# A change to a kernel

A Trainium2 kernel in Tile. Each change is traced through the code before it is run; then its result is given, and at the end why.

## The inputs

From the reference program:

~~~python
D_MODEL = 1024
BATCH = 1
SEQ = 512
DEPTH = 2
GRID_W = 64
CTX_LEN = 256
EPS = 1e-6
FOURIER_HEADS = 4
FOURIER_HEAD_DIM = D_MODEL // 8
FOURIER_WIDTH = FOURIER_HEADS * FOURIER_HEAD_DIM
HEAD_DIM = 64
N_Q_HEADS = (D_MODEL // 2) // HEAD_DIM
N_KV_HEADS = 2
GQA_GROUP = N_Q_HEADS // N_KV_HEADS
ATTN_WIDTH = N_Q_HEADS * HEAD_DIM
KV_WIDTH = N_KV_HEADS * HEAD_DIM
Q_END = FOURIER_WIDTH + ATTN_WIDTH
IN_WIDTH = Q_END + 2 * KV_WIDTH
MIX_WIDTH = FOURIER_WIDTH + ATTN_WIDTH
WINDOW = 128
BLOCK = 128
ROPE_THETA = 10000.0
POOL_WINDOWS = (2, 4, 8, 16)
POOL_GROUP = D_MODEL // len(POOL_WINDOWS)
FFN_HIDDEN = ((-(-8 * D_MODEL // 3)) + 255) // 256 * 256
N_EVEN = (DEPTH + 1) // 2
N_ODD = DEPTH // 2
kernel_name = "hybrid_fourier_window_pool_dit"
_drawn_inputs = setup_inputs
def setup_inputs(seed: int = 0) -> dict:
    key = jax.random.key(seed)
    ks = jax.random.split(key, 18)
    f32 = jnp.float32
    def nrm(k, shape, s=1.0):
        return s * jax.random.normal(k, shape, f32)
    return {
        'x': nrm(ks[0], (BATCH, SEQ, D_MODEL)),
        'c': nrm(ks[1], (BATCH, D_MODEL)),
        'ctx': nrm(ks[2], (BATCH, CTX_LEN, D_MODEL)),
        'c_ctx': nrm(ks[3], (D_MODEL,)),
        'ada_w': nrm(ks[4], (DEPTH, D_MODEL, 6 * D_MODEL), 0.5 * D_MODEL ** -0.5),
        'ada_b': nrm(ks[5], (DEPTH, 6 * D_MODEL), 0.02),
        'norm_mix_g': 1.0 + nrm(ks[6], (DEPTH, D_MODEL), 0.05),
        'norm_ffn_g': 1.0 + nrm(ks[7], (DEPTH, D_MODEL), 0.05),
        'mix_in_w': nrm(ks[8], (N_EVEN, D_MODEL, IN_WIDTH), D_MODEL ** -0.5),
        'mix_out_w': nrm(ks[9], (N_EVEN, MIX_WIDTH, D_MODEL), MIX_WIDTH ** -0.5),
        'attn_sink': nrm(ks[10], (N_EVEN, N_Q_HEADS), 0.5),
        'pool_w': nrm(ks[11], (N_ODD, len(POOL_WINDOWS), POOL_GROUP, POOL_GROUP), POOL_GROUP ** -0.5),
        'pool_scale': 1.0 + nrm(ks[12], (N_ODD, D_MODEL), 0.1),
        'ffn_w1': nrm(ks[13], (DEPTH, D_MODEL, FFN_HIDDEN), D_MODEL ** -0.5),
        'ffn_w3': nrm(ks[14], (DEPTH, D_MODEL, FFN_HIDDEN), D_MODEL ** -0.5),
        'ffn_w2': nrm(ks[15], (DEPTH, FFN_HIDDEN, D_MODEL), FFN_HIDDEN ** -0.5),
        'final_g': 1.0 + nrm(ks[16], (D_MODEL,), 0.05),
    }
def setup_inputs(seed=0):
    import zlib
    import numpy as np
    out = dict(_drawn_inputs(seed))
    spreads = {}
    factors = {'ctx': 3.798, 'norm_mix_g': 3.625, 'norm_ffn_g': 2.669, 'attn_sink': 8.0}
    for name, (base, spread) in spreads.items():
        noise = np.random.default_rng([zlib.crc32(name.encode()), seed]).standard_normal(out[name].shape)
        drawn = base * np.exp(spread * noise) if base else spread * noise
        out[name] = __import__('jax').numpy.asarray(drawn.astype(out[name].dtype))
    for name, factor in factors.items():
        out[name] = (out[name] * factor).astype(out[name].dtype)
    return out
~~~

## The kernel

This version passes the check below. Parts that the changes do not touch are left out, as marked.

~~~python
from contextlib import ExitStack
import concourse.bass as bass
import concourse.tile as tile
from concourse import mybir
from concourse.masks import make_identity
from concourse._compat import with_exitstack
F32 = mybir.dt.float32
F32R = mybir.dt.float32r
BF16 = mybir.dt.bfloat16
AF = mybir.ActivationFunctionType
ALU = mybir.AluOpType
AX = mybir.AxisListType
PSUM = bass.MemoryType.PSUM
P = 128
T = 512
L = 256
KT = 8
D = 1024
NHID = 22
GROUPS = [(0, 8), (8, 8), (16, 6)]
QUARTERED = (frozenset(range(6, NHID)), frozenset(range(4, NHID)))
NA = 16
EPS = 1e-6
WINS = (2, 4, 8, 16)
NEG = -1e38
# ... lines 26 to 50 left out
):
    nc = tc.nc
    cp = ctx.enter_context(tc.tile_pool(name="cp", bufs=1))
    wp_ = ctx.enter_context(tc.tile_pool(name="wp", bufs=3))
    pb = ctx.enter_context(tc.tile_pool(name="pb", bufs=2))
    mm = ctx.enter_context(tc.tile_pool(name="mm", bufs=3, space=PSUM))
    fl = ctx.enter_context(tc.tile_pool(name="fl", bufs=1, space=PSUM))
    wide = ExitStack()
    ss = wide.enter_context(tc.tile_pool(name="ss", bufs=2, space=PSUM))
    def act(out, in_, func=AF.Copy, **kw):
        return nc.scalar.activation(out=out, in_=in_, func=func, **kw)
    DVE, ACT, PE = mybir.EngineType.DVE, mybir.EngineType.Activation, mybir.EngineType.PE
    def last(engine):
        return next(q for q in reversed(nc.cur_bb.bb.instructions) if q.engine == engine)
    def pinned(engine, f, *a):
        with tc.issue_after(last(engine)):
            f(*a)
    def f32(ap):
        return ap.bitcast(F32)
    def big(name):
        return pb.tile([P, 4, T], F32R, tag="b8", bufs=4, name=name)
    def pick(pool, tag):
        return pb if tag == "tmp" else pool
    cond_sb = cp.tile([P, KT, 2], F32, name="cond_sb")
    nc.sync.dma_start(out=cond_sb, in_=cond)
    h = cp.tile([P, KT, T], F32, name="h")
    for i, j in ((0, 2), (2, 4), (4, 6), (6, 8)):
        nc.sync.dma_start(out=h[:, i:j, :], in_=xT[:, i:j, :])
    adaB_sb = cp.tile([P, 2, 48], F32, name="adaB_sb")
    g_sb = cp.tile([P, 6, KT], F32, name="g_sb")
    sink_sb = cp.tile([P, 8], F32, name="sink_sb")
    ones = cp.tile([P, P], F32, name="ones")
    nc.vector.memset(ones, 1.0)
    eps = cp.tile([P, 1], F32, name="eps")
    nc.vector.memset(eps, EPS)
    ident = cp.tile([P, P], F32, name="ident")
    make_identity(nc, ident)
    identb = cp.tile([P, P], BF16, name="identb")
    nc.vector.tensor_copy(identb, ident)
    mask_f = wp_.tile([P, 2, P], F32, tag="whi", bufs=3, name="mask_f")
    nc.vector.memset(mask_f, 0.0)
    nc.gpsimd.affine_select(out=mask_f[:, 0, :], in_=mask_f[:, 0, :], pattern=[[1, P]],
                            compare_op=ALU.is_ge, fill=NEG, base=0, channel_multiplier=-1)
    nc.gpsimd.affine_select(out=mask_f[:, 1, :], in_=mask_f[:, 1, :], pattern=[[-1, P]],
                            compare_op=ALU.is_ge, fill=NEG, base=0, channel_multiplier=1)
    mask = cp.tile([P, 2, P], BF16, name="mask")
    nc.vector.tensor_copy(mask, mask_f)
    nsink = cp.tile([P, 8], F32, name="nsink")
    condB = cp.tile([P, D], F32, name="condB")
    def raw_tile(n, name):
        return wp_.tile([P, n], F32, tag="raw", bufs=4, name=name)
    alt = {"pool": None}
    class Stream:
        def __init__(self, units, LD=4, LS=2):
            self.units, self.LD, self.LS, self.raw, self.ready, self.used = units, LD, LS, [], [], 0
            self.whole, self.slots = {i for i, u in enumerate(units) if len(u) > 2}, 0
        def load(self, n):
            while len(self.raw) < min(n, len(self.units)):
                src, m = self.units[len(self.raw)][:2]
                self.raw.append(raw_tile(m, "w_r"))
                nc.sync.dma_start(out=self.raw[-1], in_=src)
        def fill(self, used):
            while len(self.ready) < min(used + self.LS, len(self.units)):
                k = len(self.ready)
                if k in self.whole:
                    break
                self.load(k + 1)
                self.ready.append(self.split(self.raw[k]))
            self.load(used + self.LD)
        def split(self, src):
            n = src.shape[-1]
            hi, lo = self.slots_for(n)
            act(hi, src)
            nc.vector.tensor_tensor(lo, src, f32(hi), op=ALU.subtract)
            return hi, lo
        def slots_for(self, n):
            pool, t = (wp_, "") if alt["pool"] is None or self.slots % 2 == 0 else (alt["pool"], "2")
            self.slots += 1
            return [pool.tile([P, n], F32R, tag=w + t, bufs=3, name=m) for w, m in (("whi", "w_h"), ("wlo", "w_l"))]
        def take(self, n):
            k = len(self.ready)
            self.load(k + n)
            self.ready += [None] * n
            return self.raw[k:k + n]
        def skip(self, n):
            self.used += n
            self.load(self.used + self.LD)
        def get(self):
            self.used += 1
            self.fill(self.used)
            return self.ready[self.used - 1]
        def peek(self, n):
            self.load(self.used + n + 1)
            return self.raw[self.used + n]
    def passes(acc, w, m, start, stop, shared=False):
        (wh, wl), (mh, ml) = w, m
        nc.tensor.matmul(acc, wh, mh, start=start, stop=False, skip_group_check=shared)
        nc.tensor.matmul(acc, wl, mh, start=False, stop=False, skip_group_check=shared)
        nc.tensor.matmul(acc, wh, ml, start=False, stop=stop, skip_group_check=shared)
    def ada_load(src, alloc):
        units = []
        for u in range(4):
            units.append(alloc())
            nc.sync.dma_start(out=units[-1], in_=src[:, 2 * u:2 * u + 2, :].rearrange("p k c -> p (k c)"))
        return units
    def ada_cols(rows, ps2, nt, ncond):
        for t in range(nt):
            nc.tensor.transpose(ps2[:, t * P:(t + 1) * P], rows[:, t * P:(t + 1) * P], ident)
        red = cp.tile([P, nt, ncond], F32, tag=f"adared{nt}", bufs=2, name="red")
        v = ps2.rearrange("p (t g c) -> p t c g", t=nt, g=4, c=32)[:, :, 0:ncond, :]
        nc.vector.tensor_reduce(out=red, in_=v, op=ALU.add, axis=AX.X)
        return red
    ada = [cp.tile([P, 48], F32, name=f"ada{l}") for l in range(2)]
    class AdaCols:
        def __init__(self, blocks):
            self.tasks = [(l, t) for l, t0 in blocks for t in range(t0, t0 + 8)]
            self.raw, self.done, self.alone = [], 0, False
        def load(self, n):
            while len(self.raw) < min(n, len(self.tasks)):
                l, t = self.tasks[len(self.raw)]
                self.raw.append(pf.tile([P, 1024], F32, tag="adar", bufs=1, name="ada_r") if self.alone
                                else raw_tile(1024, "ada_r"))
                nc.sync.dma_start(out=self.raw[-1], in_=adaR[48 * l + t])
        def step(self, ahead=1):
            if self.done == len(self.tasks):
                return
            self.load(self.done + 1)
            (l, t), r = self.tasks[self.done], self.raw[self.done]
            nc.vector.scalar_tensor_tensor(out=r, in0=r, scalar=1.0, in1=condB, op0=ALU.mult, op1=ALU.mult,
                                           accum_out=ada[l][:, t:t + 1])
            self.done += 1
            if t % 8 == 7:
                c = slice(t - 7, t + 1)
                nc.vector.tensor_tensor(ada[l][:, c], ada[l][:, c], adaB_sb[:, l, c], op=ALU.add)
            self.load(self.done + ahead)
    class Norm:
        def __init__(self, pool, n, warm_at=1, sq=("tmp", 8, "tmp", 8), eng=None, direct=1, pool_at=()):
            self.pool_at = pool_at
            self.pool, self.n, self.warm_at, self.sq, self.eng = pool, n, warm_at, sq, eng
            self.nacc, self.parts = KT - direct, []
        def add(self, kt, src):
            sq, n = self.sq, self.n
            tag, bufs = sq[:2] if kt else sq[2:]
            s = pick(self.pool, tag).tile([P, n], F32, tag=tag, bufs=bufs, name="sq")
            if kt in self.pool_at:
                nc.gpsimd.tensor_tensor(s, src, src, op=ALU.mult)
            else:
                act(s, src, AF.Square)
            if kt == self.warm_at:
                warm = cp.tile([P, 1], F32, tag="warm", bufs=2, name="warm")
                act(warm, s[:, 0:1], AF.Sqrt)
            if kt == 0 or kt >= self.nacc:
                self.parts.append(s)
            else:
                (self.eng or nc.vector).tensor_tensor(self.parts[0], self.parts[0], s, op=ALU.add)
        def rstd_cols(self, ps=None):
            if ps is None:
                ps = mm.tile([P, 512], F32, tag="mm", name="nrm_ps")
            nb = self.n // P
            for m, src_ in enumerate(self.parts):
                for b in range(nb):
                    nc.tensor.matmul(ps[:, b:b + 1], src_[:, b * P:(b + 1) * P], ones[:, 0:1],
                                     start=(m == 0 and b == 0), stop=(m == len(self.parts) - 1 and b == nb - 1))
            std = cp.tile([P, nb], F32, tag="stdc", bufs=2, name="std")
            act(std, ps[:, 0:nb], AF.Sqrt, scale=1.0 / D, bias=eps)
            rs = cp.tile([P, nb], F32, tag="stdc", bufs=2, name="rs")
            nc.vector.reciprocal(out=rs, in_=std)
            return rs
        def rstd_short(self):
            rs = self.rstd_cols()
            bc = mm.tile([P, 512], F32, tag="mm", name="bc_ps")
            for b in range(self.n // P):
                nc.tensor.matmul(bc[:, b * P:(b + 1) * P], rs[:, b:b + 1].broadcast_to([P, P]), ident, start=True,
                                 stop=True)
            return bc
        def rstd(self, evac=False, banks=None):
            n, nb = self.n, self.n // P
            R = 32 * nb
            ps = banks[0] if banks else mm.tile([P, 512], F32, tag="mm", name="nrm_ps")
# ... lines 230 to 234 left out
            std = cp.tile([P, P], F32, tag="std", bufs=2, name="std")
            act(std[:R], ps[:R, 0:P], AF.Sqrt, scale=1.0 / D, bias=eps[:R])
            rs = cp.tile([P, P], F32, tag="std", bufs=2, name="rs")
            nc.vector.reciprocal(out=rs[:R], in_=std[:R])
            bc = banks[1] if banks else mm.tile([P, 512], F32, tag="mm", name="bc_ps")
# ... lines 240 to 244 left out
            rstd = self.pool.tile([P, n], F32, tag="Uh" if n == T else "gr", bufs=1, name="rstd")
            act(rstd, bc[:, :n])
            return rstd
    class Lead:
        def __init__(self, l, A, alloc, wb):
            self.l, self.A, self.alloc, self.hs = l, A, alloc, []
            self.wb = [wb[:, 0:P], wb[:, P:2 * P]]
        def shift(self, m, raw):
            for k in range(KT):
                b, r = ada[self.l][:, 24 + k:25 + k], raw[:, k * P:(k + 1) * P]
                if k == 0:
                    nc.vector.tensor_scalar_mul(self.wb[m], r, b)
                else:
                    nc.vector.scalar_tensor_tensor(out=self.wb[m], in0=r, scalar=b, in1=self.wb[m], op0=ALU.mult,
                                                   op1=ALU.add)
        def add(self, kt):
            hi, lo = self.alloc(kt, 0), self.alloc(kt, 1)
            scaled(h[:, kt, :], self.A[:, kt:kt + 1], hi, lo)
            self.hs.append((hi, lo))
        def product(self):
# ... lines 265 to 267 left out
            self.hp = ss.tile([P, 1024], F32, tag="s", name="h_ps")
# ... lines 269 to 273 left out
            ps = mm.tile([P, 512], F32, tag="mm", name="sh_ps")
            for m in range(2):
                nc.tensor.matmul(ps[:, m:m + 1], self.wb[m], ones[:, 0:1], start=True, stop=True)
            b = cp.tile([P, 2], F32, tag="lb", bufs=1, name="lb")
            act(b, ps[:, 0:2])
            self.b = b
        def result(self, rstd, sf):
            rb = sf("rb")
            act(rb, rstd)
            z1 = sf("z1")
            nc.vector.tensor_tensor(z1, self.hp[:, 0:512], rb, op=ALU.mult)
            si = sf("si")
            act(si, z1, AF.Silu, bias=self.b[:, 0:1])
            z3 = sf("z3")
            nc.vector.tensor_tensor(z3, self.hp[:, 512:1024], rb, op=ALU.mult)
            av = sf("av")
            nc.vector.scalar_tensor_tensor(out=av, in0=z3, scalar=self.b[:, 1:2], in1=si, op0=ALU.add, op1=ALU.mult)
            return av
    def scaled(h_, a, hi, lo):
        act(hi, h_, scale=a)
        nc.vector.scalar_tensor_tensor(out=lo, in0=h_, scalar=a, in1=f32(hi), op0=ALU.mult, op1=ALU.subtract)
    def norm_apply(pool, src, n, rstd, A, B, hi, lo, late=None, u=None):
        if u is None:
            u = pb.tile([P, n], F32, tag="tmp", bufs=8, name="nrm_u")
        nc.vector.scalar_tensor_tensor(out=u, in0=src, scalar=A, in1=rstd, op0=ALU.mult, op1=ALU.mult)
        act(hi, u, AF.Identity, bias=B)
        if late:
            late()
        def low():
            nc.vector.scalar_tensor_tensor(out=lo, in0=u, scalar=B, in1=f32(hi), op0=ALU.add, op1=ALU.subtract)
        if late is None:
            low()
        return low
    def scale_cols(l, t0, gi, name):
        a = cp.tile([P, KT], F32, name=name)
        nc.vector.scalar_tensor_tensor(out=a, in0=ada[l][:, t0:t0 + KT], scalar=1.0, in1=g_sb[:, gi, :],
                                       op0=ALU.add, op1=ALU.mult)
        return a
    def ffn_units(l):
        u = []
        for gi, (j0, nj) in enumerate(GROUPS):
            for j in range(j0, j0 + nj):
                whole = (True,) if j in QUARTERED[l] else ()
                u += [(w1[l, j], 1024) + whole, (w3[l, j], 1024) + whole]
            u += [(w2a[l, gi, dt] if gi < 2 else w2b[l, dt], nj * P) for dt in range(KT)]
        return u
    def wo_unit(dt, half):
        return wo[dt][:, half * 512:half * 512 + 512], 512
    ws = Stream([(wf[i], 1024) for i in range(4)] + [wo_unit(dt, half) for half in range(2) for dt in range(KT)]
                + ffn_units(0) + [(wp[0], 1024), (wp[1], 1024)] + ffn_units(1))
    with ExitStack() as es:
        pa = es.enter_context(tc.tile_pool(name="pa", bufs=1))
        pt = es.enter_context(tc.tile_pool(name="pt", bufs=2))
        def sl(name, n=512, dt=F32, tag="tmp", bufs=8):
            return pick(pt, tag).tile([P, n], dt, tag=tag, bufs=bufs, name=name)
        condS = sl("condS", n=256, tag="gr", bufs=1).rearrange("p (k c) -> p k c", k=KT)
        nc.vector.memset(condS, 0.0)
        act(condS[:, :, 0:2], cond_sb, AF.Silu)
        warm = cp.tile([P, 1], F32, tag="warm", bufs=2, name="warm")
        act(warm, condS[:, 0, 0:1], AF.Sqrt, scale=0.0)
        nx = Norm(pt, T, warm_at=None, direct=3, pool_at=(1, 4))
        for k in range(KT):
            nx.add(k, h[:, k, :])
        xn = []
        s1 = ss.tile([P, 1024], F32, tag="s", name="s_kv")
        s2 = ss.tile([P, 1024], F32, tag="s", name="s_cx")
        rstd_x = nx.rstd(evac=True)
        ctx_sb = [sl("ctx_sb", tag="ft", bufs=4) for _ in range(4)]
        ctx_v = [ctx_sb[k // 2][:, (k % 2) * L:(k % 2 + 1) * L] for k in range(KT)]
        XH, XL = [[big(n) for _ in range(2)] for n in ("XH", "XL")]
        perm_sb = pa.tile([P, P], F32, name="perm_sb")
        St = sl("St", tag="Ul", bufs=1)
        misc = s2[:, 512:1024]
        mcols, nu = [], [0]
        def unit():
            nu[0] += 1
            return raw_tile(512, "ada_q") if nu[0] % 3 == 0 else sl("ada_q", tag="q", bufs=8)
        adau = []
        def ada_rows(units, ps, n):
            for u, r in enumerate(units):
                for k in range(2):
                    kt = 2 * u + k
                    g = kt % 4
                    nc.tensor.matmul(ps[32 * g:32 * g + 32, :], condS[:, kt, :], r[:, k * n:(k + 1) * n],
                                     start=(kt < 4), stop=(kt >= 4), tile_position=(0, 32 * g))
        def mod_rows(kt):
            ada_rows(adau[kt], misc[:, 0:256], 256)
            rows = sl("rows", n=256)
            act(rows, misc[:, 0:256])
            return rows
        def mod_cols(kt, rows):
            red = ada_cols(rows, misc[:, 256:512], 2, 2)
            m = cp.tile([P, 2, 2], F32, name=f"mcol{kt}")
            b = adaB_sb[:, 0, kt:kt + 9:8]
            nc.vector.tensor_tensor(m, red, b.unsqueeze(2).broadcast_to([P, 2, 2]), op=ALU.add)
            a = cp.tile([P, 2], F32, name=f"acol{kt}")
            nc.vector.tensor_scalar(a, m[:, 1, :], 1.0, g_sb[:, 0, kt:kt + 1], op0=ALU.add, op1=ALU.mult)
            mcols.append((a, m))
        wkv = []
        war = []
        def load_kt(kt):
            raw = sl("wa_r", n=774, tag="d3", bufs=8)[:, 0:768]
            adau.append(ada_load(adaP[kt], unit))
            if kt == 0:
                nc.sync.dma_start(out=adaB_sb, in_=adaB)
                nc.sync.dma_start(out=g_sb, in_=gains)
            nc.sync.dma_start(out=raw, in_=wa[kt])
            war.append(raw)
        wsp = []
        def split_w(kt):
            raw = war[kt]
            wh = wp_.tile([P, 512], F32R, tag="whi", bufs=3, name="wa_h")
            act(wh, raw[:, 0:512])
            wl = wp_.tile([P, 512], F32R, tag="wlo", bufs=3, name="wa_l")
            nc.vector.tensor_tensor(wl, raw[:, 0:512], f32(wh), op=ALU.subtract)
            if kt % 2 == 0:
                wkv.append([sl("wkv", n=640, dt=F32R, tag="p", bufs=10) for _ in range(2)])
            kh, kl = [t[:, (kt % 2) * 256:(kt % 2) * 256 + 256] for t in wkv[-1]]
            act(kh, raw[:, 512:768])
            nc.vector.tensor_tensor(kl, raw[:, 512:768], f32(kh), op=ALU.subtract)
            wsp.append((wh, wl, kh, kl))
        def prep_x(kt):
            a, m = mcols[kt]
            xh, xl = XH[kt // 4][:, kt % 4, :], XL[kt // 4][:, kt % 4, :]
            norm_apply(pt, h[:, kt, :], T, rstd_x, a[:, 0:1], m[:, 0, 0:1], xh, xl)
            xn.append((xh, xl))
        def project_x(kt, tiles):
            wh, wl, kh, kl = wsp[kt]
            for j in tiles:
                if j < 2:
                    w = (kh[:, j * P:(j + 1) * P], kl[:, j * P:(j + 1) * P])
                else:
                    w = (wh[:, (j - 2) * P:(j - 1) * P], wl[:, (j - 2) * P:(j - 1) * P])
                passes(accs[j], w, xn[kt], kt == 0, kt == KT - 1)
        cn = []
        def prep_ctx(kt):
            a, m = mcols[kt]
            c = sl("cn", dt=F32R, tag="gf"[kt % 2], bufs=(2, 4)[kt % 2])
            ch, cl = c[:, 0:L], c[:, L:2 * L]
            norm_apply(pt, ctx_v[kt], L, rstd_c, a[:, 1:2], m[:, 0, 1:2], ch, cl)
            cn.append((ch, cl))
        def project_ctx(kt):
            for j in range(2):
                c0 = (kt % 2) * 256 + j * P
                w = [t[:, c0:c0 + P] for t in wkv[kt // 2]]
                passes(s2[:, j * L:(j + 1) * L], w, cn[kt], kt == 0 and j == 0, kt == KT - 1 and j == 1)
        dh, dl = [], []
        def dft_constants():
            for c0, n in ((0, 772), (772, 774)):
                dr = raw_tile(n, "dft_r")
                nc.sync.dma_start(out=dr, in_=dft[:, c0:c0 + n])
                a = sl("dh", n=774, dt=F32R, tag="d3", bufs=8)
                act(a[:, :n], dr)
                b = sl("dl", n=774, dt=F32R, tag="d3", bufs=8)
                nc.vector.tensor_tensor(b[:, :n], dr, f32(a[:, :n]), op=ALU.subtract)
                dh.append(a)
                dl.append(b)
# ... lines 431 to 443 left out
        accs += [mm.tile([P, 512], F32, tag="mm", name=f"q_ps{j}") for j in range(3)]
        accs.append(fl.tile([P, 512], F32, tag="fl", name="q_ps3"))
# ... lines 446 to 479 left out
        KH = [sl(f"KH{i}", n=774, dt=F32R, tag="d3", bufs=8) for i in range(2)]
        KL = [sl(f"KL{i}", n=774, dt=F32R, tag="d3", bufs=8) for i in range(2)]
        QS = [sl(f"QS{i}", dt=F32R, tag="q", bufs=8) for i in range(8)]
        VS = pa.tile([P, 6, 2, 64], F32, name="VS")
        def take(src, sw):
            r0 = sl("r_0", n=640, tag="p", bufs=10)[:, 0:512]
            act(r0, src)
            return r0, sw
        def swap(r0, sw):
            nc.tensor.matmul(sw, perm_sb, r0, start=True, stop=True)
            t1 = sl("r_t1")
            nc.gpsimd.tensor_tensor(t1, r0, Ct, op=ALU.mult)
            return t1, sw
        def rot(t1, sw):
            t2 = sl("r_t2")
            nc.vector.tensor_tensor(t2, sw, St, op=ALU.mult)
            r = sl("r_r")
            nc.vector.tensor_tensor(r, t1, t2, op=ALU.add)
            return r
        def split_k(src, c0, n):
            for kv in range(2):
                a, b = slice(64 * kv, 64 * kv + 64), slice(64 - 64 * kv, 128 - 64 * kv)
                act(KH[kv][a, c0:c0 + n], src[a, :])
                nc.vector.tensor_tensor(KL[kv][a, c0:c0 + n], src[a, :], f32(KH[kv][a, c0:c0 + n]), op=ALU.subtract)
                act(KH[kv][b, c0:c0 + n], src[a, :])
                act(KL[kv][b, c0:c0 + n], f32(KL[kv][a, c0:c0 + n]))
        def split_q(j, r):
            for kv in range(2):
                a, b = slice(64 * kv, 64 * kv + 64), slice(64 - 64 * kv, 128 - 64 * kv)
                q = QS[4 * kv + j]
                act(q[a, :], r[a, :])
                nc.vector.tensor_tensor(q[b, :], r[a, :], f32(q[a, :]), op=ALU.subtract)
        def values(c, v, vp):
            n = v.shape[-1] // P
            for b in range(n):
                nc.tensor.transpose(vp[:, b * P:(b + 1) * P], v[:, b * P:(b + 1) * P], ident)
            act(VS[:, c:c + n, :, :].rearrange("p b k d -> p (b k d)"), vp)
# ... lines 517 to 536 left out
        def dcon(t, c0, n, rows=P):
            return (dh[t][:rows, c0:c0 + n], dl[t][:rows, c0:c0 + n])
        CD, SD = dcon(0, 0, P), dcon(0, P, P)
        CE = [dcon(0, 256 + 258 * i, 258) for i in range(2)]
        SO = [dcon(1, 258 * i, 258) for i in range(2)]
        RW = dcon(1, 516, 258, rows=2)
        us = []
        def fourier_in(i):
            w = ws.get()
            fp = fl.tile([P, 512], F32, tag="fl", name="f_ps")
            for kt in range(KT):
                s_ = slice(kt * P, (kt + 1) * P)
                passes(fp, (w[0][:, s_], w[1][:, s_]), xn[kt], kt == 0, kt == KT - 1)
                if kt == KT - 1:
                    us.append(sl("f_sb", tag="f", bufs=4))
                    act(us[-1], fp)
                yield
        def fourier_dft(i):
            f = us[i]
            U = sl("U", n=514, tag="ft", bufs=4)
# ... lines 557 to 565 left out
            gp = fl.tile([P, 512], F32, tag="fl", name="g_ps")
# ... lines 567 to 574 left out
            ep = fl.tile([P, 512], F32, tag="fl", name="e_ps")
# ... lines 576 to 587 left out
            op = fl.tile([P, 512], F32, tag="fl", name="o_ps")
# ... lines 589 to 597 left out
        def blocks(i):
            return [b for b in (i - 1, i, i + 1) if 0 <= b < 4]
        def scores(i, jp, s_, st):
# ... lines 601 to 606 left out
            sp = ss.tile([P, 1024], F32, tag="s", name="s_ps")
# ... lines 608 to 623 left out
        def recip(jp, nm, sm):
            d4 = sl("d4", n=4, tag="d4", bufs=2)
            nc.vector.tensor_tensor(d4.rearrange("p (k j) -> p k j", k=2), nm.rearrange("p (k j) -> p k j", k=2),
                                    sink_sb.rearrange("p (k j) -> p k j", k=2)[:, :, 2 * jp:2 * jp + 2], op=ALU.add)
            e4 = sl("e4", n=4, tag="e4", bufs=2)
            act(e4, d4, AF.Exp)
            s4 = sl("s4", n=4, tag="s4", bufs=2)
            nc.vector.tensor_tensor(s4, sm, e4, op=ALU.add)
            r4 = sl("r4", n=4, tag="r4", bufs=4)
            nc.vector.reciprocal(out=r4, in_=s4)
            return r4
        def attn_out(i, jp, st):
            kbs = blocks(i) + [4, 5]
            N = len(kbs)
            nm, sm, Ps = st
            def turn(n):
                tp = mm.tile([P, 512], F32, tag="mm", name="t_ps")
                for c in range(4):
                    nc.tensor.transpose(tp[:, c * P:(c + 1) * P], Ps[c][:, n * P:(n + 1) * P], ident)
                th = sl("th")
                act(th, tp)
                return th
            ops = mm.tile([P, 512], F32, tag="mm", name="pv_ps")
# ... lines 647 to 672 left out
        def mix_part(dt, half, mh, ml):
            w = ws.get()
            acc = (fl if half == 0 else mm).tile([P, 512], F32, tag="fl" if half == 0 else "mm", name="mo_ps")
            for k in range(4):
                s_ = slice(k * P, (k + 1) * P)
                passes(acc, (w[0][:, s_], w[1][:, s_]), (mh[:, k, :], ml[:, k, :]), k == 0, k == 3)
                if k == 3:
                    nc.vector.scalar_tensor_tensor(out=h[:, dt, :], in0=acc, scalar=ada[0][:, 16 + dt:17 + dt],
                                                   in1=h[:, dt, :], op0=ALU.mult, op1=ALU.add)
                yield
        def inputs():
            for n in range(4):
                yield from fourier_in(n)
        def dfts():
            for n in range(4):
                yield from fourier_dft(n)
        def mixes():
            for dt in range(KT):
                yield from mix_part(dt, 0, YH, YL)
        f_in, f_dft, f_mix = inputs(), dfts(), mixes()
        def run(gen, n):
            for _ in range(n):
                next(gen, None)
        def stats():
            return sl("nm", n=4, tag="nm", bufs=4), sl("sm", n=4, tag="sm", bufs=4), [None] * 4
# ... lines 698 to 705 left out
        vp = ss.tile([P, 1024], F32, tag="s", name="v_ps")
# ... lines 707 to 709 left out
        units = [(i, jp) for i in range(4) for jp in range(2)]
        st = stats()
        for s_ in range(4):
# ... lines 713 to 716 left out
            if s_ == 1:
                q3 = swap(q3[0], mm.tile([P, 512], F32, tag="mm", name="sw_ps"))
# ... lines 719 to 721 left out
        ADA, DFT, MIX = (2, 2, 2, 2, 4, 4, 4, 4), (0, 5, 5, 6, 0, 0, 0, 0), (0, 0, 0, 0, 9, 9, 8, 6)
        def fill(u, n, N):
            def due(c):
                return c[u] * (n + 1) // N - c[u] * n // N
            if u == 0:
                run(f_in, 2)
            run(f_dft, due(DFT))
            run(f_mix, due(MIX))
            for _ in range(due(ADA)):
                pinned(DVE, acol.step)
        for u, (i, jp) in enumerate(units):
# ... lines 733 to 740 left out
            if u == 0:
                run(f_in, 32)
                YH, YL, OH, OL = [big(n) for n in ("YH", "YL", "OH", "OL")]
# ... lines 744 to 746 left out
        while acol.done < len(acol.tasks):
            acol.step()
        nrm = Norm(pt, T, eng=nc.gpsimd, direct=2)
        Af = scale_cols(0, 32, 2, "Af0")
        lead = Lead(0, Af, lambda kt, m: sl("hA", n=(512, 640)[m], dt=F32R, tag="qp"[m], bufs=(8, 10)[m])[:, 0:512],
                    sl("wb", tag="g", bufs=2))
        for dt in range(KT):
            for _ in mix_part(dt, 1, OH, OL):
                pass
            nrm.add(dt, h[:, dt, :])
            lead.add(dt)
        rstd = nrm.rstd()
        lead.product()
    pf = ctx.enter_context(tc.tile_pool(name="pf", bufs=2))
    stage = ExitStack()
    pq = bh = bl = None
    alt["pool"] = pf
    def sf(name, n=512, dt=F32, tag="tmp", bufs=8):
        return pick(pf, tag).tile([P, n], dt, tag=tag, bufs=bufs, name=name)
    acol1 = AdaCols([(0, 40)] + [(1, 8 * k) for k in range(6)])
    class Quarters:
        def __init__(self, pool, l, hn, us):
            self.pool, self.hn, self.us = pool, hn, us
            self.B = ada[l][:, 24:32]
            self.dB = cp.tile([P, 4], F32, name="dB")
            nc.vector.tensor_tensor(self.dB, self.B[:, 4:8], self.B[:, 0:4], op=ALU.subtract)
            self.t, self.f, self.ahead, self.work = {}, {}, [], []
        def pieces(self):
            for n in (3, 1, 2, 4):
                f = self.f[n] = self.pool.tile([P, 4, 256], F32, tag="s", bufs=2, name="t_f")
                for k in range(4):
                    ua, ub, o = self.us[k], self.us[k + 4], f[:, k, :]
                    if n == 1:
                        nc.vector.tensor_tensor(o, ua[:, 256:512], ua[:, 0:256], op=ALU.subtract)
                    else:
                        src = ub[:, 0:256] if n == 4 else ub[:, 256:512]
                        other = ua[:, 256:512] if n == 3 else self.f[n // 2][:, k, :]
# ... lines 784 to 786 left out
                hi = self.pool.tile([P, 4, 256], F32R, tag="t", bufs=8, name="t_h")
                act(hi, f)
                lo = self.pool.tile([P, 4, 256], F32R, tag="t", bufs=8, name="t_l")
                nc.vector.tensor_tensor(lo, f, f32(hi), op=ALU.subtract)
                self.t[n] = (hi, lo)
                yield
        def low(self, hi, lo, src, dram):
            act(hi, src)
            act(lo, f32(hi), scale=-1.0)
            nc.gpsimd.dma_start(out=lo, in_=dram, accum_op=ALU.add)
            return hi, lo
        def prepare(self):
# ... lines 799 to 803 left out
            s12 = self.pool.tile([P, 1024], F32, tag="s", bufs=2, name="s_f")
# ... lines 805 to 808 left out
            s34 = self.pool.tile([P, 1024], F32, tag="s", bufs=2, name="s_f")
            nc.vector.tensor_tensor(s34[:, 0:512], r1[:, 0:512], r3[:, 0:512], op=ALU.subtract)
            nc.vector.tensor_tensor(s34[:, 512:1024], r1[:, 512:1024], s12[:, 512:1024], op=ALU.subtract)
            hi, lo = [self.pool.tile([P, 512], F32R, tag="a22" + t, bufs=2, name="w_" + t) for t in "hl"]
            n["a22"] = self.low(hi, lo, r3[:, 512:1024], d3[:, 512:1024])
            n["s34"] = ws.split(s34)
            yield
        def step(self, i):
            if i == 0:
                self.work.append(self.prepare())
            next(self.work[0])
            if i == 2:
                self.work.pop(0)
        def moving(self, n, k):
            if n[0] == "t":
                return [x[:, k, :] for x in self.t[int(n[1])]]
            kt, c = k + (4 if n[1] == "2" else 0), slice(0, 256) if n[2] == "1" else slice(256, 512)
            return [x[:, c] for x in self.hn[kt]]
        def product(self, acc, w, c0, m, start=False):
            for k in range(4):
                s_ = slice(c0 + k * P, c0 + k * P + P)
                passes(acc, [x[:, s_] for x in w], self.moving(m, k), start and k == 0, k == 3, True)
        def run(self, left):
            w = self.ahead.pop(0)
            ws.skip(2)
            r = [self.ps.tile([P, 256], F32, tag=f"q{q}", bufs=1, name="h_ps") for q in range(4)]
# ... lines 835 to 850 left out
            if left > 0:
                self.step(2)
            if left > 1:
                self.step(0)
            self.product(r[2], w["s34"], 512, "b22")
            nc.vector.tensor_tensor(y[:, q1], x[:, q1], r[2], op=ALU.add)
            act(si[:, q1], y[:, q1], AF.Silu)
            self.product(r[3], w["a22"], 0, "t4")
            nc.vector.tensor_tensor(c[:, q0], x[:, q1], r[3], op=ALU.add)
            av = sf("av")
            nc.vector.tensor_tensor(av, si, c, op=ALU.mult)
            return av
    def ffn(l, rstd, A, lead, each=None, then=None):
        nonlocal ss
        phase = ExitStack()
        pool = phase.enter_context(tc.tile_pool(name="pt8", bufs=1, reuse_waits="tile"))
        nrm = Norm(pf, T)
        hn, late, us = [], [], []
        quartered = sorted(QUARTERED[l])
        for kt in range(KT):
            if kt % 4 == 0:
                HH, HL = big("hnh"), big("hnl")
            hh, hl = HH[:, kt % 4, :], HL[:, kt % 4, :]
            us.append(sf("nrm_u", tag="a", bufs=NA) if quartered else None)
            late.append(norm_apply(pf, h[:, kt, :], T, rstd, A[:, kt:kt + 1], ada[l][:, 24 + kt:25 + kt], hh, hl,
                                   late[-1] if late else (lambda: None), us[-1]))
            hn.append((hh, hl))
        late[-1]()
        if quartered:
            quarters = Quarters(pool, l, hn, us)
            pieces = quarters.pieces()
        order, narrow = ExitStack(), ExitStack()
        if quartered:
            order.enter_context(tc.manual_schedule(engines={PE}))
        for gi, (j0, nj) in enumerate(GROUPS):
            a = []
            for j in range(j0, j0 + nj):
                if j == 0:
                    av = lead.result(rstd, sf)
                elif j in quartered:
                    if j == quartered[0]:
                        wide.close()
                        quarters.ps = narrow.enter_context(tc.tile_pool(name="sq", bufs=1, space=PSUM,
                                                                        reuse_waits="tile"))
                    av = quarters.run(j0 + nj - 1 - j)
                else:
                    wA, wB = ws.get(), ws.get()
                    hp = ss.tile([P, 1024], F32, tag="s", name="h_ps")
                    for kt in range(KT):
                        s_ = slice(kt * P, (kt + 1) * P)
                        for m, w in enumerate((wA, wB)):
                            passes(hp[:, m * 512:(m + 1) * 512], (w[0][:, s_], w[1][:, s_]), hn[kt], kt == 0,
                                   kt == KT - 1)
                    si = sf("si")
                    act(si, hp[:, 0:512], AF.Silu)
                    av = sf("av")
                    nc.vector.tensor_tensor(av, si, hp[:, 512:1024], op=ALU.mult)
                ah, al = sf("ah", dt=F32R, tag="a", bufs=NA), sf("al", dt=F32R, tag="a", bufs=NA)
                act(ah, av)
                nc.vector.tensor_tensor(al, av, f32(ah), op=ALU.subtract)
                a.append((ah, al))
                if quartered and j < quartered[0]:
                    for _ in range((0, 1, 2, 1, 0, 0)[j]):
                        next(pieces)
                    if j + 1 == quartered[0]:
                        for i in (0, 1, 2, 0):
                            quarters.step(i)
                if l == 0 and j > 0:
                    acol1.alone = j + 1 >= quartered[0]
                    for _ in range(2 if 2 < j < quartered[0] else 1):
                        acol1.step()
            if gi == len(GROUPS) - 1:
                phase.close()
                if then:
                    then()
            for dt in range(KT):
                wh, wl = ws.get()
                if j0 + nj in quartered and dt >= KT - 3:
                    for i in ((0,), (1,), (2, 0))[dt - KT + 3]:
                        quarters.step(i)
                acc = mm.tile([P, 512], F32, tag="mm", name="w2_ps")
                for j in range(nj):
                    s_ = slice(j * P, (j + 1) * P)
                    passes(acc, (wh[:, s_], wl[:, s_]), a[j], j == 0, j == nj - 1)
                nc.vector.scalar_tensor_tensor(out=h[:, dt, :], in0=acc, scalar=ada[l][:, 40 + dt:41 + dt],
                                               in1=h[:, dt, :], op0=ALU.mult, op1=ALU.add)
                if l == 0 and gi < 2:
                    for n in range(2):
                        acol1.alone = n == 1 or dt == KT - 1
                        acol1.step()
                if gi == len(GROUPS) - 1:
                    nrm.add(dt, h[:, dt, :])
                    if each:
                        each(dt)
        order.close()
        if quartered:
            narrow.close()
            ss = wide.enter_context(tc.tile_pool(name="ss", bufs=2, space=PSUM, reuse_waits="tile"))
        return nrm
    xs, A1, PX = [], [], []
    def pool_stage():
        nonlocal pq, bh, bl
        pq = stage.enter_context(tc.tile_pool(name="pq", bufs=1, reuse_waits="tile"))
        bh = pq.tile([P, 4, 536], F32R, tag="bh", bufs=1, name="bh")
        bl = pq.tile([P, 4, 40], F32R, tag="bl", bufs=1, name="bl")
    def pool_band_load(g):
        br = raw_tile(536, "band_r")
        nc.sync.dma_start(out=br, in_=band[:, 536 * g:536 * g + 536])
        act(bh[:, g, :], br)
        for c, o in ((0, 0), (8, 384)):
            nc.vector.tensor_tensor(bl[:, g, c:c + 8], br[:, o:o + 8], f32(bh[:, g, o:o + 8]), op=ALU.subtract)
    pw, shift = [], []
    def pool_shift(u):
        raw = ws.peek(2)
# ... lines 965 to 975 left out
    def pool_in(kt):
        if kt == 0:
            A1.append(scale_cols(1, 8, 1, "Am1"))
        if kt % 4 == 0:
            PX.append((big("pxh"), big("pxl")))
        xs.append([t[:, kt % 4, :] for t in PX[-1]])
        scaled(h[:, kt, :], A1[0][:, kt:kt + 1], *xs[-1])
        if kt < 4:
            pool_band_load(kt)
        if kt in (5, 6):
            pool_shift(kt - 5)
    nrm = ffn(0, rstd, Af, lead, pool_in, pool_stage)
    rs_c = nrm.rstd_cols()
    G1 = cp.tile([P, KT], F32, name="G1")
    nc.vector.tensor_tensor(G1, ada[1][:, 16:24], g_sb[:, 5, :], op=ALU.mult)
    nrm = Norm(pq, T, sq=("sq", 4, "sqa", 1), eng=nc.gpsimd, direct=4)
    spans = ((0, 0, 256, 0, 0, 0), (3, 256, 512, 136, 504, 8), (1, 120, 264, 392, 0, 0), (2, 248, 392, 392, 0, 0))
    def pool_z(g):
# ... lines 994 to 996 left out
        zp = ss.tile([P, 1024], F32, tag="s", name="z_ps")
        zs = []
        for half in range(2):
# ... lines 1000 to 1006 left out
            zh, zl = [pq.tile([P, 512], F32R, tag="z", bufs=10, name=n) for n in ("zh", "zl")]
# ... lines 1008 to 1017 left out
    def pool_band(g, zs):
        for t in range(2):
            dt = 2 * g + t
            acc = mm.tile([P, 512], F32, tag="mm", name="pl_ps")
# ... lines 1022 to 1034 left out
    for u in range(2):
        ps = mm.tile([P, 512], F32, tag="mm", name="wsh_ps")
        nc.tensor.matmul(ps, ones, shift[u], start=True, stop=True)
        shift[u] = pq.tile([P, 512], F32, tag="shift", bufs=2, name="shift")
# ... lines 1039 to 1054 left out
def _host_layout(i):
# ... lines 1056 to 1058 left out
    def kt_major(a):
        return c_(a.reshape(-1, P, a.shape[-1]).transpose(1, 0, 2))
    def unit(a):
        k, m = a.shape
        return c_(a.reshape(k // P, P, m // P, P).transpose(2, 1, 0, 3)).reshape(m // P, P, k)
    def cols(a):
        return c_(a.reshape(-1, P).T)
# ... lines 1066 to 1115 left out
        lo, hi = np.clip(t - w_ // 2, 0, T), np.clip(t + w_ // 2, 0, T)
# ... lines 1117 to 1121 left out
def kernel(**inputs):
# ... lines 1123 to 1130 left out
    for name, a in host.items():
        arrays[f"in_{name}_dram"] = a
        args.append(nc.dram_tensor(f"in_{name}_dram", a.shape, _mybir.dt.from_np(a.dtype), kind="ExternalInput").ap())
    args.append(nc.dram_tensor("out_0_dram", (KT, P, T), _mybir.dt.from_np(_np.dtype("float32")),
# ... lines 1135 to 1141 left out
~~~

## The check

Each version is built for the chip and then run in the instruction-level simulator with its race detector on. The run must end, and the outputs must be finite and agree with the reference within bounds. A version can fail by a data race, a semaphore race, a deadlock, NaN or inf, wrong values, a read of memory that it has not written, or a refusal by the build. The simulator fills memory that was never written with NaN and refuses most reads of bytes that still belong to an earlier tile. Tile gives a tile its slot at its first write; tiles of one tag take their slots in the order in which the code first writes them, while other ready work may be reordered; a deadlock over slots is found when the kernel is built.

## Change 1, to the kernel above

~~~diff
--- before.py
+++ after.py
@@ -69,8 +69,6 @@
         return ap.bitcast(F32)
     def big(name):
         return pb.tile([P, 4, T], F32R, tag="b8", bufs=4, name=name)
-    def pick(pool, tag):
-        return pb if tag == "tmp" else pool
     cond_sb = cp.tile([P, KT, 2], F32, name="cond_sb")
     nc.sync.dma_start(out=cond_sb, in_=cond)
     h = cp.tile([P, KT, T], F32, name="h")
@@ -103,30 +101,36 @@
     class Stream:
         def __init__(self, units, LD=4, LS=2):
             self.units, self.LD, self.LS, self.raw, self.ready, self.used = units, LD, LS, [], [], 0
-            self.whole, self.slots = {i for i, u in enumerate(units) if len(u) > 2}, 0
+            self.whole, self.slots = {i for i, u in enumerate(units) if u[2:] == ("whole",)}, 0
+            self.alone = {i for i, u in enumerate(units) if u[2:] == ("alone",)}
         def load(self, n):
             while len(self.raw) < min(n, len(self.units)):
                 src, m = self.units[len(self.raw)][:2]
+                if len(self.raw) in self.alone:
+                    self.raw.append(None)
+                    continue
                 self.raw.append(raw_tile(m, "w_r"))
                 nc.sync.dma_start(out=self.raw[-1], in_=src)
         def fill(self, used):
-            while len(self.ready) < min(used + self.LS, len(self.units)):
+            while len(self.ready) < len(self.units):
                 k = len(self.ready)
-                if k in self.whole:
+                if k in self.whole or k >= used + self.LS + (k in self.alone):
                     break
                 self.load(k + 1)
-                self.ready.append(self.split(self.raw[k]))
+                self.ready.append(self.split(self.raw[k]) if k not in self.alone else self.by_dma(self.units[k]))
             self.load(used + self.LD)
+        def by_dma(self, unit):
+            hi, lo = self.slots_for(unit[1])
+            nc.gpsimd.dma_start(out=hi, in_=unit[0])
+            act(lo, f32(hi), scale=-1.0)
+            nc.gpsimd.dma_start(out=lo, in_=unit[0], accum_op=ALU.add)
+            return hi, lo
         def split(self, src):
             n = src.shape[-1]
             hi, lo = self.slots_for(n)
             act(hi, src)
             nc.vector.tensor_tensor(lo, src, f32(hi), op=ALU.subtract)
             return hi, lo
-        def slots_for(self, n):
-            pool, t = (wp_, "") if alt["pool"] is None or self.slots % 2 == 0 else (alt["pool"], "2")
-            self.slots += 1
-            return [pool.tile([P, n], F32R, tag=w + t, bufs=3, name=m) for w, m in (("whi", "w_h"), ("wlo", "w_l"))]
         def take(self, n):
             k = len(self.ready)
             self.load(k + n)
@@ -142,6 +146,10 @@
         def peek(self, n):
             self.load(self.used + n + 1)
             return self.raw[self.used + n]
+        def slots_for(self, n):
+            pool, t = (wp_, "") if alt["pool"] is None or self.slots % 2 == 0 else (alt["pool"], "2")
+            self.slots += 1
+            return [pool.tile([P, n], F32R, tag=w + t, bufs=3, name=m) for w, m in (("whi", "w_h"), ("wlo", "w_l"))]
     def passes(acc, w, m, start, stop, shared=False):
         (wh, wl), (mh, ml) = w, m
         nc.tensor.matmul(acc, wh, mh, start=start, stop=False, skip_group_check=shared)
@@ -168,7 +176,7 @@
         def load(self, n):
             while len(self.raw) < min(n, len(self.tasks)):
                 l, t = self.tasks[len(self.raw)]
-                self.raw.append(pf.tile([P, 1024], F32, tag="adar", bufs=1, name="ada_r") if self.alone
+                self.raw.append(pf.tile([P, 1024], F32, tag="adar", bufs=2, name="ada_r") if self.alone
                                 else raw_tile(1024, "ada_r"))
                 nc.sync.dma_start(out=self.raw[-1], in_=adaR[48 * l + t])
         def step(self, ahead=1):
@@ -182,7 +190,7 @@
             if t % 8 == 7:
                 c = slice(t - 7, t + 1)
                 nc.vector.tensor_tensor(ada[l][:, c], ada[l][:, c], adaB_sb[:, l, c], op=ALU.add)
-            self.load(self.done + ahead)
+            self.load(self.done + ahead + self.alone)
     class Norm:
         def __init__(self, pool, n, warm_at=1, sq=("tmp", 8, "tmp", 8), eng=None, direct=1, pool_at=()):
             self.pool_at = pool_at
@@ -191,7 +199,7 @@
         def add(self, kt, src):
             sq, n = self.sq, self.n
             tag, bufs = sq[:2] if kt else sq[2:]
-            s = pick(self.pool, tag).tile([P, n], F32, tag=tag, bufs=bufs, name="sq")
+            s = self.pool.tile([P, n], F32, tag=tag, bufs=bufs, name="sq")
             if kt in self.pool_at:
                 nc.gpsimd.tensor_tensor(s, src, src, op=ALU.mult)
             else:
@@ -294,7 +302,7 @@
         nc.vector.scalar_tensor_tensor(out=lo, in0=h_, scalar=a, in1=f32(hi), op0=ALU.mult, op1=ALU.subtract)
     def norm_apply(pool, src, n, rstd, A, B, hi, lo, late=None, u=None):
         if u is None:
-            u = pb.tile([P, n], F32, tag="tmp", bufs=8, name="nrm_u")
+            u = pool.tile([P, n], F32, tag="tmp", bufs=8, name="nrm_u")
         nc.vector.scalar_tensor_tensor(out=u, in0=src, scalar=A, in1=rstd, op0=ALU.mult, op1=ALU.mult)
         act(hi, u, AF.Identity, bias=B)
         if late:
@@ -313,9 +321,9 @@
         u = []
         for gi, (j0, nj) in enumerate(GROUPS):
             for j in range(j0, j0 + nj):
-                whole = (True,) if j in QUARTERED[l] else ()
+                whole = ("whole",) if j in QUARTERED[l] else ()
                 u += [(w1[l, j], 1024) + whole, (w3[l, j], 1024) + whole]
-            u += [(w2a[l, gi, dt] if gi < 2 else w2b[l, dt], nj * P) for dt in range(KT)]
+            u += [(w2a[l, gi, dt] if gi < 2 else w2b[l, dt], nj * P) + (() if l else ("alone",)) for dt in range(KT)]
         return u
     def wo_unit(dt, half):
         return wo[dt][:, half * 512:half * 512 + 512], 512
@@ -325,7 +333,7 @@
         pa = es.enter_context(tc.tile_pool(name="pa", bufs=1))
         pt = es.enter_context(tc.tile_pool(name="pt", bufs=2))
         def sl(name, n=512, dt=F32, tag="tmp", bufs=8):
-            return pick(pt, tag).tile([P, n], dt, tag=tag, bufs=bufs, name=name)
+            return pt.tile([P, n], dt, tag=tag, bufs=bufs, name=name)
         condS = sl("condS", n=256, tag="gr", bufs=1).rearrange("p (k c) -> p k c", k=KT)
         nc.vector.memset(condS, 0.0)
         act(condS[:, :, 0:2], cond_sb, AF.Silu)
@@ -761,8 +769,8 @@
     stage = ExitStack()
     pq = bh = bl = None
     alt["pool"] = pf
-    def sf(name, n=512, dt=F32, tag="tmp", bufs=8):
-        return pick(pf, tag).tile([P, n], dt, tag=tag, bufs=bufs, name=name)
+    def sf(name, n=512, dt=F32, tag="tmp", bufs=6):
+        return pf.tile([P, n], dt, tag=tag, bufs=bufs, name=name)
     acol1 = AdaCols([(0, 40)] + [(1, 8 * k) for k in range(6)])
     class Quarters:
         def __init__(self, pool, l, hn, us):
@@ -864,7 +872,7 @@
         nonlocal ss
         phase = ExitStack()
         pool = phase.enter_context(tc.tile_pool(name="pt8", bufs=1, reuse_waits="tile"))
-        nrm = Norm(pf, T)
+        nrm = Norm(pf, T, sq=("tmp", 6, "tmp", 6))
         hn, late, us = [], [], []
         quartered = sorted(QUARTERED[l])
         for kt in range(KT):
@@ -915,10 +923,11 @@
                     if j + 1 == quartered[0]:
                         for i in (0, 1, 2, 0):
                             quarters.step(i)
-                if l == 0 and j > 0:
-                    acol1.alone = j + 1 >= quartered[0]
-                    for _ in range(2 if 2 < j < quartered[0] else 1):
-                        acol1.step()
+                if l == 0 and j > 0 or l == 1 and j > quartered[0]:
+                    acol1.alone = l == 1 or j + 1 >= quartered[0]
+                    for _ in range(2 if j < quartered[0] else 1):
+                        if l or acol1.done < 48:
+                            acol1.step()
             if gi == len(GROUPS) - 1:
                 phase.close()
                 if then:
@@ -935,8 +944,7 @@
                 nc.vector.scalar_tensor_tensor(out=h[:, dt, :], in0=acc, scalar=ada[l][:, 40 + dt:41 + dt],
                                                in1=h[:, dt, :], op0=ALU.mult, op1=ALU.add)
                 if l == 0 and gi < 2:
-                    for n in range(2):
-                        acol1.alone = n == 1 or dt == KT - 1
+                    for n in range(2 if dt % 3 == 2 or dt == 0 else 1):
                         acol1.step()
                 if gi == len(GROUPS) - 1:
                     nrm.add(dt, h[:, dt, :])
~~~

### Trace

1. The diff in order.
 - `pick` goes; tag "tmp" moves from `pb` to the pool each caller names.
 - `Stream` gets kinds "whole" and "alone". `load` puts `None` in `raw` for alone units. `fill` prepares them one unit further ahead through `by_dma` (tags whi/wlo and whi2/wlo2). `slots_for` only moves.
 - `AdaCols`: "adar" has 2 buffers and `step` loads one more task when alone.
 - `Norm.add` and `norm_apply` allocate from their own pool.
 - `ffn_units`: layer 0 w2 units become alone.
 - `sl` uses `pt`. `sf` uses `pf` with 6 "tmp" buffers, and the `Norm` in `ffn` follows.
 - `ffn`: the calls to `acol1.step` are spread differently, with a cap of 48 in layer 0 and new calls in layer 1. This touches columns of `ada[0]` and `ada[1]`.

2. Is `pick` still called anywhere? The printed callers were `Norm.add`, `sl` and `sf`, and all three are rewritten. Space per partition: `pb` loses 8 x 2048 = 16384 bytes. While `pt` is open it gains 16384. Afterwards `pf` gains 6 x 2048 = 12288 for tmp and 4096 for the second "adar" buffer, again 16384. Both phases are level, so no new shortage arises.

3. Do mixed tmp counts meet in one pool? In `pf`, `sf` gives 6 and `Norm(pf, T, sq=("tmp", 6, "tmp", 6))` gives 6. `norm_apply` with 8 allocates only when `u is None`. For both layers `quartered` is non-empty, so `sf("nrm_u", tag="a", ...)` is passed as `u`. The `pq` norm uses tags "sq" and "sqa". This closes on the argument `us[-1]`.

4. Can a consumer meet `None` in `raw`? `take` serves the whole units w1/w3, which are never alone. `fill` selects `by_dma` for k in `alone`. `peek(2)` in `pool_shift` runs from `each(dt)` at dt = 5 and 6 of the last w2 group, after `ws.get()`. At dt = 5, `used` stands at w2 unit 6 and `raw[used + 2]` is the first `wp` unit; at dt = 6 it is the second. Neither is alone, so both have a tile.

5. Is `by_dma` legal and ordered? `hi` is float32r and the source float32. The Trainium skill's DMA page gives casts and accumulation to the GpSimd queue only, and both DMAs are on `nc.gpsimd`. The accumulating DMA reads `lo`, written by `act(lo, f32(hi), scale=-1.0)`, which reads `hi`. Each link passes through tracked tiles, so Tile puts a completion wait on it. The same page warns about an accumulate beside another access to its bytes; that tile dependency separates the two. The result is src - hi, the same residual as `split`, provided the cast rounds as `act` does.

6. Could weight slots lock up? Alone units are prepared up to `used + 3`. Two pools with 3 pairs each give six pairs, alternating. Three or so prepared pairs plus the current one fit, and older ones are freed by their matmuls.

7. Does "adar" with two buffers hold what `step` loads? While alone, after task d is finished, `load(done + 2)` leaves tasks d+1 and d+2 held. The task d tile was last touched by its `scalar_tensor_tensor`, already issued, so the third allocation has a release to wait on. Tasks 48 and 49, loaded at the end of layer 0, sit in these two slots until layer 1. That does not block the stream, since `raw` tiles are separate.

8. Tasks of `acol1`: `[(0, 40)] + [(1, 8 * k) for k in range(6)]` gives 56. Tasks 0-7 are `ada[0]` columns 40-47; tasks 8-55 are `ada[1]` columns 0-47. So tasks 48-55 write `ada[1]` columns 40-47.
 Old count in layer 0, with quartered[0] = 6: j = 1, 2 give 2; j = 3, 4, 5 give 6; j = 6, 7 give 2, making 10. Then w2 gives 16 (26), j = 8..15 gives 8 (34), w2 gives 16 (50), and j = 16..21 gives 6 (56). All were done inside `ffn(0)`.

9. New count in layer 0: j = 1..5 give 10 and j = 6, 7 give 2, making 12. Group 0 w2 gives two steps at dt = 0, 2, 5 and one at the other five: 11 (23). Layer 0 reads columns 40-47 there; tasks 0-7 ended by j = 4, and the bias add came with t = 47. Group 1: 8 (31), then w2 11 (42). Group 2: 6 (48). The guard `if l or acol1.done < 48` lets the sixth through at done = 47. Layer 0 ends with done = 48, so `ada[1]` columns 0-39 are complete. `scale_cols(1, 8, 1, "Am1")`, `G1` (16-23) and the layer 1 norm shift (24-31) are covered.

10. Are columns 40-47 of `ada[1]` written before layer 1 reads them? In layer 1, `quartered[0]` = 4, and the condition is `l == 1 and j > quartered[0]`.
 - j = 0..4: no step.
 - j = 5, 6, 7: one step each, tasks 48, 49, 50, columns 40, 41, 42. `t % 8 == 7` is false, so `adaB_sb` is not added.
 - Group 0 then enters its w2 loop at once, with `scalar=ada[l][:, 40 + dt:41 + dt]`.
 - dt = 0, 1, 2 read columns that lack their bias.
 - dt = 3 reads column 43, whose task 51 is issued only at j = 8 of the next group. dt = 4..7 read columns 44-47, issued at j = 9..12.

11. Does something else fill them? The step call in the w2 loop is under `if l == 0 and gi < 2`, so layer 1 gets none there. `ada[1]` is a `cp` tile allocated once and never memset in the printed lines. Lines 1039 to 1054, around the second `ffn` call, are left out; the passing version had finished all 56 tasks before them and needed no step there. The body of `ffn` itself is fully visible by its line numbers.

12. Could Tile's reordering rescue the read? Dependencies follow the order of the code. The read of column 43 comes before its writer, so at most the writer waits for the reader. The DVE read of a never-written [P, 1] scalar happens on every schedule, and it multiplies `acc` into `h[:, 3, :]`.

13. Forecast: the certain fault is the layer 1, group 0 read of `ada[1]` columns 43-47 before anything writes them. NaN in `h` and missing biases in columns 40-42 are its followers or companions, met no earlier as a reported fault. The rounding of the casting DMA is only a possible concern. A read of unwritten memory should be what the check meets first, with NaN as the other way it could be reported.

Verdict before the run: it reads memory that it has not written, or goes out of bounds (chance of passing: 4 in 100).

### Result

The version read memory that it had not written, or went out of bounds.

~~~text
RuntimeError: Attempt to read data for sbuf tensor ada1_107 (id: 20) accessed memory that's uninitialized
~~~

## Trying a fix

Step 10 of the trace already found this fault: `ada1_107` is `ada[1]`, and the `ffn` w2 loop reads columns 43 to 47 in group 0 before tasks 51 to 55 exist. The repair must finish tasks 48 to 55, with the bias, before that loop.

~~~diff
--- before.py
+++ after.py
@@ -924,5 +924,5 @@
                         for i in (0, 1, 2, 0):
                             quarters.step(i)
-                if l == 0 and j > 0 or l == 1 and j > quartered[0]:
+                if l == 1 or j > 0:
                     acol1.alone = l == 1 or j + 1 >= quartered[0]
                     for _ in range(2 if j < quartered[0] else 1):
~~~

With `quartered[0]` = 4, layer 1 takes two steps at each of j = 0 to 3. Those eight calls finish tasks 48 to 55, and t = 47 adds the bias to all eight columns before group 0 reads them. Later calls return at once. Layer 0 keeps its counts, and no tile or slot is added. Wrong values from the casting DMA of `by_dma`, or a race that the first fault hid, remain possible, but seem less likely than a pass. Chance of passing: 86 in 100.

The patched version passed the check.

The pass confirms that the read of unwritten columns is gone, in the simulator only, since the patched version was not run on a chip. The patch cures the fault: the order of the steps is what changed, and the cap of 48 in layer 0 stays. It gives up the change's placing of the layer 1 steps after j = 4. Two steps at each of j = 4 to 7, with both the condition and the `range` changed for layer 1, would also give eight before the loop (not run).

## Why change 1 failed

The deciding rule is in the check's own text: a version can fail by a read of memory that it has not written, and the read of column 43 of `ada[1]` is one. Tile orders conflicting accesses as the code writes them, so a producer called after its reader cannot supply the value. Before the change, all 56 tasks finished in layer 0, and that protected `scalar=ada[l][:, 40 + dt:41 + dt]` in layer 1. A chip would be harmed too: the code puts the writers after the reads, so leftover bytes would scale `acc` into `h` (not run).

The trace in hindsight. The cause was reached before the run. Steps 8 to 10 decided it, and their counts hold: 12, 23, 31, 42 and 48 in the new layer 0, against 10, 26, 34, 50 and 56 in the old one.

The companion fault that step 10 named, columns 40 to 42 without their bias, is absent from the patched version: task 55 has t = 47 and triggers the add at j = 3, before the w2 loop. The pass also settles, for the simulator only, the doubt about the rounding in `by_dma`; the one about the weight and "adar" slots is settled by the build, where a deadlock over slots is found. Step 11 noted the left-out lines around the second `ffn` call; the message bears out that nothing there filled all the columns.

To carry over. When a change spreads the steps of a column-by-column producer over later loops, count the steps issued before each consumer's first read, including the final bias add that fires only on the last column of a block of eight. Do this separately for each layer, since `quartered[0]` differs.
